# A change to a kernel

A Trainium2 kernel in raw Bass. Each change is traced through the code before it is run; then its result is given, and at the end why.

## The inputs

From the reference program:

~~~python
D_MODEL = 1024
BATCH = 1
SEQ = 256
DEPTH = 2
N_HEADS = 8
HEAD_DIM = D_MODEL // N_HEADS
ROT_DIM = HEAD_DIM // 4
ROPE_THETA = 500000.0
D_FF = ((8 * D_MODEL // 3 + 255) // 256) * 256
MOBA_BLOCK = 256
MOBA_TOPK = 3
MOBA_Q_CHUNK = 64
SB_Q_BLOCK = 128
N_A_LAYERS = DEPTH // 2
N_B_LAYERS = DEPTH - N_A_LAYERS
DEEPNORM_ALPHA = (2.0 * DEPTH) ** 0.25
DEEPNORM_BETA = (8.0 * DEPTH) ** -0.25
LN_EPS = 1e-5
N_SUB = 3
NEG_INF = -1e30
kernel_name = 'yoco_moba_stickbreak_macaron_deepnorm_adaln'
_drawn_inputs = setup_inputs
def setup_inputs(seed: int = 0) -> dict:
    key = jax.random.key(seed)
    ks = jax.random.split(key, 14)
    d, f = D_MODEL, D_FF
    nrm = jax.random.normal
    return {
        'x': nrm(ks[0], (BATCH, SEQ, d), jnp.float32),
        'c': nrm(ks[1], (BATCH, d), jnp.float32),
        'w_ada': nrm(ks[2], (DEPTH, d, 3 * N_SUB * d), jnp.float32) * (0.1 * d ** -0.5),
        'b_ada': nrm(ks[3], (DEPTH, 3 * N_SUB * d), jnp.float32) * 0.01,
        'ln_g': 1.0 + 0.02 * nrm(ks[4], (DEPTH, N_SUB, d), jnp.float32),
        'ln_b': 0.02 * nrm(ks[5], (DEPTH, N_SUB, d), jnp.float32),
        'w_ffn_in': nrm(ks[6], (DEPTH, 2, d, 2 * f), jnp.float32) * d ** -0.5,
        'w_ffn_out': nrm(ks[7], (DEPTH, 2, f, d), jnp.float32) * (f ** -0.5 * DEEPNORM_BETA),
        'w_qkv_a': nrm(ks[8], (N_A_LAYERS, d, 3 * d), jnp.float32) * d ** -0.5,
        'w_q_b': nrm(ks[9], (N_B_LAYERS, d, d), jnp.float32) * d ** -0.5,
        'w_kv_ada': nrm(ks[10], (d, 2 * d), jnp.float32) * (0.1 * d ** -0.5),
        'b_kv_ada': nrm(ks[11], (2 * d,), jnp.float32) * 0.01,
        'w_kv_b': nrm(ks[12], (d, 2 * d), jnp.float32) * d ** -0.5,
        'w_o': nrm(ks[13], (DEPTH, d, d), jnp.float32) * (d ** -0.5 * DEEPNORM_BETA),
    }
def setup_inputs(seed=0):
    import zlib
    import numpy as np
    out = dict(_drawn_inputs(seed))
    spreads = {}
    factors = {'b_ada': 8.0, 'b_kv_ada': 8.0}
    for name, (base, spread) in spreads.items():
        noise = np.random.default_rng([zlib.crc32(name.encode()), seed]).standard_normal(out[name].shape)
        drawn = base * np.exp(spread * noise) if base else spread * noise
        out[name] = __import__('jax').numpy.asarray(drawn.astype(out[name].dtype))
    for name, factor in factors.items():
        out[name] = (out[name] * factor).astype(out[name].dtype)
    return out
~~~

## The kernel

This version passes the check below. Parts that the changes do not touch are left out, as marked.

~~~python
from contextlib import ExitStack
import numpy as np
import concourse.bass as bass
from concourse import mybir
F32 = mybir.dt.float32
F32R = mybir.dt.float32r
BF16 = mybir.dt.bfloat16
ACT = mybir.ActivationFunctionType
ALU = mybir.AluOpType
AX = mybir.AxisListType
P = 128
D = 1024
SEQ = 256
KT = D // P
TT = SEQ // P
HEADS = 8
# ... lines 17 to 19 left out
STEPS = DFF // 256
# ... lines 21 to 24 left out
CH = 2048
RAW = 5
STAGED = 8
SPL = 5
MODS = 9
# ... lines 30 to 33 left out
N_QKV = N_FFN[0] + FFN_CHUNKS
N_WO = [N_QKV + 12, 0]
N_FFN[1] = N_WO[0] + 4
N_KV = N_FFN[1] + FFN_CHUNKS
N_FFN[2] = N_KV + 8
N_Q = N_FFN[2] + FFN_CHUNKS
N_WO[1] = N_Q + 4
N_FFN[3] = N_WO[1] + 4
N_ALL = N_FFN[3] + FFN_CHUNKS
KV = 2
ORDER = [(0, 0), (0, 1), (0, 3), (0, 4), (0, 6), (0, 7), (0, 2), (0, 5),
# ... lines 45 to 47 left out
BIAS_AT = [{0: 0, KV: MODS, 1: MODS + 2}[layer] + j for layer, j in ORDER]
def unit(layer, j):
    return ORDER.index((layer, j))
H_OF = [(unit(0, 0), unit(0, 1), None),
# ... lines 52 to 54 left out
        (unit(1, 0), unit(1, 1), None),
        (unit(1, 3), unit(1, 4), 3),
        (unit(1, 6), unit(1, 7), 4)]
GATE_OF = [unit(0, 2), unit(0, 5), unit(0, 8), unit(1, 2), unit(1, 5), unit(1, 8)]
# ... lines 59 to 66 stand in the diff
C_ALL = 768
NORM_OF_FFN = [0, 2, 3, 5]
LAST_CHUNK = [N_FFN[0] + FFN_CHUNKS - 1, N_WO[0] + 3, N_FFN[1] + FFN_CHUNKS - 1,
              N_FFN[2] + FFN_CHUNKS - 1, N_WO[1] + 3, N_FFN[3] + FFN_CHUNKS - 1]
# ... lines 71 to 108 left out
    loads, last, found = [0] * 4, [0] * 4, {}
    for u in range(2, UNITS):
        for row in range(8):
# ... lines 112 to 116 left out
ROW_AT = row_places()
FREED_BY = {unit(KV, 0): 1, unit(1, 3): 2, unit(1, 8): 4}
def build(nc, x, c, w_ada, b_ada, ln_g, ln_b, w_ffn_in, w_ffn_out, w_qkv_a, w_q_b,
          w_kv_ada, b_kv_ada, w_kv_b, w_o, consts, out):
    ctx = ExitStack()
    with ctx:
        def sb(name, shape, dt=F32):
            return ctx.enter_context(nc.sbuf_tensor(name, shape, dt))
        def sem(name):
            return ctx.enter_context(nc.semaphore(name))
        raw = sb("raw", [P, RAW, CH])
        w_hi = sb("w_hi", [P, SPL, CH], F32R)
        w_lo = sb("w_lo", [P, SPL, CH], F32R)
        ada = sb("ada", [P, 2, 1024])
        acc = sb("acc", [P, 1024])
        x_sb = sb("x_sb", [P, TT, D])
        hT_hi = sb("hT_hi", [P, KT, SEQ], F32R)
        hT_lo = sb("hT_lo", [P, KT, SEQ], F32R)
# ... lines 135 to 137 left out
        tmp = sb("tmp", [P, 1536])
        h_full = sb("h_full", [P, KT, P])
        gate = sb("gate", [P, D])
        g_row = sb("g_row", [P, D])
        b_row = sb("b_row", [P, D])
        qT = sb("qT", [P, HEADS, SEQ])
        kT = sb("kT", [P, HEADS, SEQ])
        v_sb = sb("v_sb", [P, TT, D])
        cst = sb("cst", [P, C_ALL])
        modT = sb("modT", [P, UNITS, KT])
        coef = sb("coef", [P, len(H_OF), 2, KT])
        rowsT = sb("rowsT", [P, 256])
        cond = sb("cond", [P, 8])
        total = sb("total", [P, 2 * TT])
        nmean = sb("nmean", [P, TT])
        sq = sb("sq", [P, TT])
        sd = sb("sd", [P, TT])
        rstd = sb("rstd", [P, TT])
# ... lines 156 to 160 left out
        eps_t = sb("eps_t", [P, 1])
        mx = sb("mx", [P, HEADS, 2])
        nmx = sb("nmx", [P, HEADS, 2])
        rs = sb("rs", [P, HEADS, 2])
# ... lines 165 to 171 stand in the diff
        strict = cst[:, C_STRICT:C_STRICT + P]
        keep = cst[:, C_KEEP:C_KEEP + P]
        ident_b, causal_b, strict_b = (masks[:, i, :] for i in range(3))
        cos_t = [cst[:, C_COS + ROT * t:C_COS + ROT * (t + 1)] for t in range(TT)]
        sin_t = [cst[:, C_SIN + ROT * t:C_SIN + ROT * (t + 1)] for t in range(TT)]
        silu_t = [tmp[:, 1024:1280], tmp[:, 0:256]]
        a_full = [tmp[:, 1280:1536], tmp[:, 256:512]]
        prob = tmp[:, 0:768].rearrange("p (j t) -> p j t", j=2)
        stick = tmp[:, :].rearrange("p (j t) -> p j t", j=4)
        sp_t = gate[:, 0:768].rearrange("p (j t) -> p j t", j=2)
        q_tok = [h_full[:, 4 * t:4 * t + 4, :].rearrange("p k n -> p (k n)") for t in range(TT)]
        rope_cos = [tmp[:, 1024 + 256 * t:1152 + 256 * t].rearrange("p (g r) -> p g r", g=4) for t in range(TT)]
        rope_sin = [tmp[:, 1152 + 256 * t:1280 + 256 * t].rearrange("p (g r) -> p g r", g=4) for t in range(TT)]
        z = qT[:, :, :].rearrange("p (t h) s -> p t (h s)", t=TT)
        ada_rows = [ada[:, 0, :], ada[:, 1, :], z[:, 0, :], z[:, 1, :]]
        h_fulls = [h_full[:, :, :], tmp[:, 0:1024].rearrange("p (k t) -> p k t", k=KT)]
        psum = ctx.enter_context(nc.psum_tensor("psum", [P, 8, 512], F32))
        gu = [psum[:, 0, :], psum[:, 1, :]]
        misc = [psum[:, 2, :], psum[:, 3, :]]
        misc2 = psum[:, 2:4, :].rearrange("p b n -> p (b n)")
        y = [psum[:, 4 + i, :] for i in range(4)]
        y_tok = [psum[:, 4 + 2 * t:6 + 2 * t, :].rearrange("p b n -> p (b n)") for t in range(TT)]
        raw_in = [sem(f"raw_in{i}") for i in range(RAW)]
        w_hi_ready = sem("w_hi_ready")
# ... lines 196 to 203 stand in the diff
        acc_steps = sem("acc_steps")
        sums_hi_ready = sem("sums_hi_ready")
        sums_lo_ready = sem("sums_lo_ready")
        unit_out = sem("unit_out")
# ... lines 208 to 210 left out
        x_in = [sem(f"x_in{t}") for t in range(TT)]
# ... lines 212 to 216 left out
        rows_ready = sem("rows_ready")
# ... lines 218 to 223 left out
        coef_ready = sem("coef_ready")
# ... lines 225 to 233 left out
        head_kept = sem("head_kept")
# ... lines 235 to 253 left out
        yT_lo_ready = sem("yT_lo_ready")
# ... lines 255 to 264 left out
        def ada_view(w):
            return w.rearrange("(p k) n -> p k n", k=8)
        def inner_chunk(slot, w, start, half):
            to = slot.rearrange("p (k g n) -> p k g n", k=4, g=2)
            rows = rows_by_tile(w)[:, 4 * half:4 * half + 4, :]
            return [(to[:, :, g, :], rows[:, :, start + g * DFF:start + g * DFF + 256]) for g in range(2)]
        def columns_chunk(slot, w, start, half):
            to = slot.rearrange("p (k n) -> p k n", k=4)
            rows = rows_by_tile(w)[:, 4 * half:4 * half + 4, start:start + 512]
            return [(to[:, 2 * i:2 * i + 2, :], rows[:, 2 * i:2 * i + 2, :]) for i in range(2)]
        def rows_chunk(slot, w, start):
# ... lines 276 to 283 stand in the diff
            return w_hi[:, SPLIT[n][0], :]
        def lo_of(n):
            return w_lo[:, SPLIT[n][0], :]
        @block.sync
        def _(sp):
# ... lines 289 to 296 stand in the diff
                w_in, w_out = w_ffn_in[f // 2, f % 2], w_ffn_out[f // 2, f % 2]
                for s in range(STEPS):
                    n = IN_PAIR[f][s]
                    for half in range(2):
# ... lines 301 to 305 left out
                    if f == 0 and s == 2:
                        sp.dma_start(cst[:, P:], consts[:, P:]).then_inc(cst_in, 16)
# ... lines 308 to 312 left out
                        load(n + half, columns_chunk(slot_of(n + half), w, start, half))
            def load_wo(layer):
                for j in range(4):
                    n = N_WO[layer] + j
# ... lines 317 to 349 stand in the diff
            load_wo(0)
            load_ffn(1)
            load_pairs(KV_PAIRS, w_kv_b, (D, 0, 512, D + 512))
            load_ffn(2)
# ... lines 354 to 356 left out
            for t in range(TT):
                for half in range(2):
                    sp.wait_ge(x_ready, 2 * 5 + 2 * t + half + 1)
                    cols = slice(half * (D // 2), (half + 1) * (D // 2))
                    sp.dma_start(out[0, t * P:(t + 1) * P, cols], x_sb[:, t, cols]).then_inc(out_done, 16)
            sp.wait_ge(out_done, 64)
        @block.gpsimd
        def _(pool):
            def load_unit(u):
                layer, j = ORDER[u]
                w, b = (w_kv_ada, b_kv_ada) if layer == KV else (w_ada[layer], b_ada[layer])
                if u in GATE_OF:
# ... lines 369 to 371 left out
                    nc.gpsimd.memset(gate[:, :], 0.0).then_inc(gate_cleared, 1)
                    pool.wait_ge(gate_cleared, g + 1)
                    pool.dma_start(gate[0:1, :], b[j * D:(j + 1) * D].rearrange("(a n) -> a n", a=1))\
                        .then_inc(bias_in, 16)
# ... lines 376 to 383 stand in the diff
                        .then_inc(ada_in[place], 16)
            for u in range(STAGED // 4, UNITS):
                load_unit(u)
        sums_hi, sums_lo = (h[:, 0:4, :].rearrange("p k t -> p (k t)") for h in (hT_hi, hT_lo))
# ... lines 388 to 391 left out
        def step_bank(f, s, t):
            return misc[t] if (f, s) == (0, 1) else gu[t]
        def unit_turned(f, s):
            return FIRST_UNIT[f] is not None and s % 2 == 0 and 1 < s < STEPS - 1
        def inner_bank(f, s, t):
            bank = gu[t] if s == STEPS - 1 or (f, s) == (0, 0) or (t == 0 and unit_turned(f, s)) else misc[t]
# ... lines 398 to 406 left out
        def turn_place(i, t, k):
# ... lines 408 to 410 left out
            else:
                bank, at = ((misc + y[0:2]) if t == 0 else (y[2:4] + misc))[pair], (k % 2) * P
            return bank[:, at:at + P]
        def value_bank(layer, h):
            return (misc if layer == 0 and h < 4 else gu)[h % 2][:, 0:SEQ]
# ... lines 416 to 427 left out
        def _(act):
            def split_hi(n):
                act.wait_ge(raw_in[n % RAW], 32 * (n // RAW + 1))
                if SPLIT[n][1] is not None:
                    act.wait_ge(w_used, used(SPLIT[n][1]))
                nc.scalar.activation(hi_of(n), slot_of(n), ACT.Copy).then_inc(w_hi_ready, 1)
# ... lines 434 to 488 left out
            def keep_unit(u, tiles=KT):
                act.wait_ge(unit_out, u - 1)
                for k in range(tiles):
                    src = misc[k // 4][:, (k % 4) * P:(k % 4 + 1) * P]
# ... lines 493 to 495 left out
            def gate_hi(i, last_use):
                act.wait_ge(w_used, used(last_use))
                act.wait_ge(acc_steps, MORE_STEPS + 8 * GATE_OF[i] + 8)
                nc.scalar.activation(sums_hi, acc[:, :], ACT.Copy).then_inc(sums_hi_ready, 1)
# ... lines 500 to 508 left out
            def h_pair(i, t, half):
                act.wait_ge(turned, turned_count(i, t, half))
                act.wait_ge(coef_ready, coef_count(i, half))
# ... lines 512 to 544 left out
            def keep_yT(layer, h):
                act.wait_ge(pv_ready, HEADS * layer + h + 1)
                nc.scalar.activation(yT_part(h, 0), value_bank(layer, h), ACT.Copy).then_inc(yT_hi_ready, 1)
            def keep_values(n, t, group):
                wait_tile(act, n, t)
                nc.scalar.activation(v_sb[:, t, 512 * group:512 * group + 512], gu[t], ACT.Copy).then_inc(tile_kept, 1)
# ... lines 551 to 553 left out
            def keep_heads(n, t, side, group, scale=1.0):
                act.wait_ge(tile_turned, tile_count(TURNED, n, t))
                nc.scalar.activation(side[:, 4 * group:4 * group + 4, t * P:(t + 1) * P],
                                     misc[t].rearrange("p (g t) -> p g t", g=4), ACT.Copy, scale=scale)\
                  .then_inc(head_kept, 1)
# ... lines 559 to 561 left out
            for r, w in enumerate((ln_g, ln_b)):
                act.dma_start(tmp[0:48, r * P:(r + 1) * P], w.rearrange("l s (k p) -> (l s k) p", p=P))\
                   .then_inc(rows_in, 16)
            for block_, row, b, first, rows in ((0, 0, b_ada[0], 0, 72), (0, 72, b_kv_ada, 0, 8),
                                                (1, 0, b_kv_ada, 8, 8), (1, 8, b_ada[1], 0, 72)):
                act.dma_start(tmp[row:row + rows, (2 + block_) * P:(3 + block_) * P],
                              b.rearrange("(k p) -> k p", p=P)[first:first + rows, :]).then_inc(rows_in, 16)
            act.wait_ge(c_in, 16)
            nc.scalar.activation(cond[:, :], cond[:, :], ACT.Silu).then_inc(cond_ready, 1)
            act.wait_ge(rows_turned, 1)
            nc.scalar.activation(rowsT[:, :], misc[1][:, 0:256], ACT.Copy).then_inc(rows_ready, 1)
            split_hi(0)
            for half in range(2):
                for t in range(TT):
# ... lines 576 to 582 stand in the diff
            n = N_QKV
            q0, k0, q1, k1, v0, v1 = QKV_PAIRS
            def soft_exp(h):
                act.wait_ge(nmax_ready, h + 1)
# ... lines 587 to 592 left out
            def keep_probT(h):
                act.wait_ge(probT_ready, h + 1)
                nc.scalar.activation(qT[:, h, :], y[2 + h % 2][:, 0:SEQ], ACT.Copy)
                nc.scalar.activation(kT[:, h, 0:P], y[2 + h % 2][:, SEQ:384], ACT.Copy).then_inc(probT_kept, 1)
# ... lines 597 to 600 left out
            keep_heads(q0, 0, qT, 0)
            split_hi(n + 4)
            keep_tile(k0, 0)
            keep_heads(q0, 1, qT, 0)
            split_hi(n + 5)
            keep_tile(k0, 1)
            keep_heads(k0, 0, kT, 0)
# ... lines 608 to 610 left out
            keep_heads(k0, 1, kT, 0)
# ... lines 612 to 614 left out
            keep_heads(q1, 0, qT, 1)
# ... lines 616 to 694 left out
            def stick_logs(h):
                act.wait_ge(z_ready, h + 1)
                if h >= 4:
                    act.wait_ge(pv_ready, HEADS + h - 3)
# ... lines 699 to 718 left out
            keep_heads(q1, 0, qT, 1, SCALE)
            split_hi(N_WO[1] + 2)
            keep_tile(q1, 1)
            for h in range(2, HEADS + 3):
                if h < HEADS:
                    stick_logs(h)
                if h <= HEADS + 1:
                    stick_weights(h - 2)
                if h == 2:
                    keep_heads(q1, 1, qT, 1, SCALE)
# ... lines 729 to 734 left out
                if h > HEADS:
                    split_hi(N_WO[1] + h - 6)
            split_hi(N_WO[1] + 5)
# ... lines 738 to 744 left out
        def _(dve):
            steps = [0]
            def own(instruction):
                steps[0] += 1
                instruction.then_inc(dve_step, 1)
                dve.wait_ge(dve_step, steps[0])
            def split_lo(n):
# ... lines 752 to 768 stand in the diff
                if q == 0 and 0 in rows:
                    if u == 2:
                        dve.wait_ge(start_sums, 2)
                    else:
                        dve.wait_ge(unit_out, u - 2)
                for r in rows:
                    place, loads, _ = ROW_AT[u, 2 * q + r]
                    part = ada_rows[place]
                    dve.wait_ge(ada_in[place], 16 * loads)
                    factor = cond[:, 2 * q + r:2 * q + r + 1]
                    if q == 0 and r == 0:
                        if u not in GATE_OF:
                            nc.vector.tensor_scalar(acc[:, :], part, factor, None, ALU.mult)\
                              .then_inc(acc_steps, 1)
                            continue
                        dve.wait_ge(bias_in, 16 * GATE_OF.index(u) + 16)
                        base = gate[:, :]
                    else:
                        dve.wait_ge(acc_steps, MORE_STEPS + 8 * u + 2 * q + r)
                        base = acc[:, :]
                    nc.vector.scalar_tensor_tensor(out=acc[:, :], in0=part, scalar=factor, in1=base,
# ... lines 790 to 799 stand in the diff
            def coefficients(i):
                shift, scale, norm_i = H_OF[i]
                dve.wait_ge(mod_ready, kept(scale))
                a, b = coef[:, i, 0, :], coef[:, i, 1, :]
                both = modT[:, shift:scale + 1, :]
                own(nc.vector.tensor_tensor(both, both, biasT[:, BIAS_AT[shift]:BIAS_AT[scale] + 1, :], ALU.add))
                if norm_i is None:
                    nc.vector.tensor_copy(b, modT[:, shift, :])
                    nc.vector.tensor_scalar_add(a, modT[:, scale, :], 1.0).then_inc(coef_ready, 1)
                    return
                g_t = lnT[:, 0, norm_i * KT:(norm_i + 1) * KT]
                b_t = lnT[:, 1, norm_i * KT:(norm_i + 1) * KT]
                own(nc.vector.scalar_tensor_tensor(out=b, in0=modT[:, scale, :], scalar=1.0, in1=b_t,
                                                   op0=ALU.add, op1=ALU.mult))
                own(nc.vector.tensor_tensor(b, b, modT[:, shift, :], ALU.add))
                nc.vector.scalar_tensor_tensor(out=a, in0=modT[:, scale, :], scalar=1.0, in1=g_t,
                                               op0=ALU.add, op1=ALU.mult).then_inc(coef_ready, 1)
            def inner(f, s, t):
# ... lines 818 to 820 left out
                nc.vector.tensor_tensor(a_full[t], step_bank(f, s, t)[:, 256:512], silu_t[t], ALU.mult).then_inc(a_ready, 1)
# ... lines 822 to 825 left out
            def ffn(f, operands, norm_before=None):
                n, i, first_unit = N_FFN[f], NORM_OF_FFN[f], FIRST_UNIT[f]
                def quarter(s, t):
                    at = 2 * s + t - 1
                    if at >= 16:
                        for row in ((0, 1, 2), (3, 4, 5), (6, 7), ())[at - 16]:
                            accumulate(GATE_OF[i], row // 2, (row % 2,))
# ... lines 833 to 886 left out
            def h_pair(i, t, half):
                dve.wait_ge(turned, turned_count(i, t, half))
                dve.wait_ge(coef_ready, coef_count(i, half))
# ... lines 890 to 906 left out
            def residual(i, t, half):
# ... lines 908 to 911 left out
                cols = slice(half * (D // 2), (half + 1) * (D // 2))
# ... lines 913 to 916 left out
            def mean(t):
                nc.vector.tensor_scalar(nmean[:, t:t + 1], total[:, 2 * t:2 * t + 1], total[:, 2 * t + 1:2 * t + 2],
                                        -1.0 / D, ALU.add, ALU.mult).then_inc(mean_ready, 1)
            def normalise(i, t):
                dve.wait_ge(sd_ready, 2 * i + t + 1)
                own(nc.vector.reciprocal(rstd[:, t:t + 1], sd[:, t:t + 1]))
                for half in range(2):
                    part = z[:, t, half * (D // 2):(half + 1) * (D // 2)]
                    nc.vector.tensor_scalar(part, part, nmean[:, t:t + 1], rstd[:, t:t + 1],
                                            ALU.add, ALU.mult).then_inc(xn_ready, 1)
            def x_scaled(i, t):
                dve.wait_ge(ln_row_in, 32 * (i + 1))
                dve.wait_ge(xn_ready, 4 * i + 2 * t + 2)
                nc.vector.tensor_tensor(x_sb[:, t, :], z[:, t, :], g_row[:, :], ALU.mult).then_inc(x_scaled_done, 1)
            def x_shifted(i, t):
                dve.wait_ge(x_scaled_done, 2 * i + t + 1)
                nc.vector.tensor_tensor(x_sb[:, t, :], x_sb[:, t, :], b_row[:, :], ALU.add).then_inc(x_ready, 1)
# ... lines 934 to 946 left out
            def last_norm(i):
                def centred(t):
                    nc.vector.scalar_tensor_tensor(out=x_sb[:, t, :], in0=z[:, t, :], scalar=nmean[:, t:t + 1],
                                                   in1=g_row[:, :], op0=ALU.add, op1=ALU.mult).then_inc(centre_done, 1)
                def scaled(t):
                    dve.wait_ge(sd_ready, 2 * i + t + 1)
                    own(nc.vector.reciprocal(rstd[:, t:t + 1], sd[:, t:t + 1]))
                    dve.wait_ge(centre_done, t + 1)
                    for half in range(2):
                        cols = slice(half * (D // 2), (half + 1) * (D // 2))
                        nc.vector.scalar_tensor_tensor(out=x_sb[:, t, cols], in0=x_sb[:, t, cols],
                                                       scalar=rstd[:, t:t + 1], in1=b_row[:, cols],
                                                       op0=ALU.mult, op1=ALU.add).then_inc(x_ready, 1)
# ... lines 960 to 973 left out
            def keep_yT(layer, h):
                dve.wait_ge(yT_hi_ready, HEADS * layer + h + 1)
                nc.vector.tensor_tensor(yT_part(h, 1), value_bank(layer, h), yT_part(h, 0).bitcast(F32),
                                        ALU.subtract).then_inc(yT_lo_ready, 1)
            nc.vector.memset(eps_t[:, :], EPS)
            nc.vector.memset(neg_ones[:, :], -1.0)
            nc.vector.memset(one[:, :], 1.0)
# ... lines 981 to 1003 stand in the diff
            n = N_QKV
            q0, k0, q1, k1, v0, v1 = QKV_PAIRS
            def rope(pair, t):
# ... lines 1007 to 1014 left out
                nc.vector.tensor_tensor(rope_cos[t], x_rot, cos_t[t].unsqueeze(1).to_broadcast(wide), ALU.mult)
                own(nc.vector.tensor_tensor(rope_sin[t], x_rot, sin_t[t].unsqueeze(1).to_broadcast(wide), ALU.mult))
                nc.vector.tensor_tensor(to[:, :, 0:half], rope_cos[t][:, :, 0:half], rope_sin[t][:, :, half:ROT], ALU.subtract)
                nc.vector.tensor_tensor(to[:, :, half:ROT], rope_cos[t][:, :, half:ROT], rope_sin[t][:, :, 0:half], ALU.add)\
                  .then_inc(rope_done, 1)
            def soft_max(h):
                dve.wait_ge(score_ready, h + 1)
                nc.vector.reduce_max(mx[:, h, 0:1], y[h % 2][:, 0:P], AX.X)
                own(nc.vector.reduce_max(mx[:, h, 1:2], y[h % 2][:, P:384], AX.X))
                nc.vector.tensor_scalar(nmx[:, h, :], mx[:, h, :], -SCALE, None, ALU.mult).then_inc(nmax_ready, 1)
            def soft_scale(h):
                dve.wait_ge(exp_done, h + 1)
                own(nc.vector.reciprocal(rinv[:, h, :], rs[:, h, :]))
                nc.vector.tensor_scalar(prob[:, h % 2, 0:P], prob[:, h % 2, 0:P], rinv[:, h, 0:1], None, ALU.mult)
                nc.vector.tensor_scalar(prob[:, h % 2, P:384], prob[:, h % 2, P:384], rinv[:, h, 1:2], None,
                                        ALU.mult).then_inc(prob_ready, 1)
            gate_unit = GATE_OF[1]
# ... lines 1032 to 1106 left out
            coefficients(4)
# ... lines 1108 to 1118 left out
            n, gate_unit = N_Q, GATE_OF[4]
            split_lo(n + 2)
            accumulate(gate_unit, 0)
# ... lines 1122 to 1124 left out
            split_lo(N_WO[1])
            def stick_sums(h):
# ... lines 1127 to 1129 left out
                own(nc.vector.scalar_tensor_tensor(out=sp_t[:, h % 2, :], in0=y[h % 4][:, 0:384], scalar=0.0,
                                                   in1=stick[:, h % 4, :], op0=ALU.max, op1=ALU.add))
                nc.vector.tensor_tensor(sp_t[:, h % 2, 0:P], sp_t[:, h % 2, 0:P], keep, ALU.mult)
                nc.vector.tensor_tensor(sp_t[:, h % 2, SEQ:384], sp_t[:, h % 2, SEQ:384], keep, ALU.mult)\
                  .then_inc(keepsum_ready, 1)
            for h in range(HEADS + 3):
                if h < HEADS:
                    stick_sums(h)
                if h < 2:
# ... lines 1139 to 1155 stand in the diff
            last_norm(5)
        @block.tensor
        def _(pe):
            def three(dst, stat, mov, start, stop):
                (s_hi, s_lo), (m_hi, m_lo) = stat, mov
                nc.tensor.matmul(dst, s_hi, m_hi, start=start, stop=False)
                nc.tensor.matmul(dst, s_hi, m_lo, start=False, stop=False)
                return nc.tensor.matmul(dst, s_lo, m_hi, start=False, stop=stop)
# ... lines 1164 to 1177 left out
            def turn_x(i, t):
                for k in range(KT):
                    last = nc.tensor.transpose(turn_place(i, t, k), x_sb[:, t, k * P:(k + 1) * P], ident)
                last.then_inc(turned, 2)
            def turn_unit(u):
                pe.wait_ge(acc_steps, MORE_STEPS + 8 * u + 8)
                for k in range(KT):
                    last = nc.tensor.transpose(misc[k // 4][:, (k % 4) * P:(k % 4 + 1) * P],
                                               acc[:, k * P:(k + 1) * P], ident)
                last.then_inc(unit_out, 1)
            def spread_gate(i):
                pe.wait_ge(sums_lo_ready, i + 1)
                for half in range(2):
                    cols = slice(half * 512, (half + 1) * 512)
                    nc.tensor.matmul(misc[half], neg_ones_r[:, :], sums_hi[:, cols], start=True, stop=False)
                    last = nc.tensor.matmul(misc[half], neg_ones_r[:, :], sums_lo[:, cols], start=False, stop=True)
                last.then_inc(unit_out, 1)
            def stay_busy(times):
                for _ in range(times):
                    nc.tensor.matmul(gu[0][:, 0:256], zeros[:, 0:P], zeros[:, :], start=True, stop=True)
            def wide(n, t, h=None, between=(None, None)):
                at_k, other = between
                for k in range(KT):
# ... lines 1201 to 1207 left out
                    last = three(gu[t], h_tok(k, t), w_half(n, k), k == 0, k == KT - 1)
# ... lines 1209 to 1212 left out
            def half_tile(s, t, half):
                n = IN_PAIR[0][s]
                pe.wait_ge(w_lo_ready, half_of(n, half) + 1)
                for k in range(4 * half, 4 * half + 4):
                    if k % 2 == 0:
                        pe.wait_ge(h_lo_ready, split_count(0, t, k // 2))
                    last = three(step_bank(0, s, t), h_tok(k, t), w_half(n, k), k == 0, k == KT - 1)
                if t == 1:
# ... lines 1221 to 1237 stand in the diff
            def add_rows(n, operand, t, halves=(0, 1), first=False, last=False):
                for half in halves:
                    for j in range(2):
                        hi, lo = operand(j, t)
                        m, dst = w_rows(n, j, half), y[2 * t + half]
                        nc.tensor.matmul(dst, hi, m[0], start=first and j == 0, stop=False)
                        nc.tensor.matmul(dst, hi, m[1], start=False, stop=False)
                        end = nc.tensor.matmul(dst, lo, m[0], start=False, stop=last and j == 1)
                return end
            def last_rows(chunks, operands, ready, i, between=None):
                for half in range(2):
                    for c in (1, 2):
# ... lines 1250 to 1253 left out
                        if half == 0 and c == 1 and between is not None:
                            between()
# ... lines 1256 to 1264 left out
            def lead(n, i):
                wide(n, 0, H_AFTER_NORM[i], between=(6, lambda: turn_normed(i, 1)))
# ... lines 1267 to 1275 left out
            def ffn(f, norm_before=None):
                first_unit, h, pairs = FIRST_UNIT[f], H_OF_FFN[f], IN_PAIR[f]
                if f == 0:
# ... lines 1279 to 1290 left out
                    add_rows(o, inner(0), 1, first=True).then_inc(w_used, 1)
# ... lines 1292 to 1300 left out
                for s in range(2 if f == 0 else 1, STEPS):
# ... lines 1302 to 1325 left out
                    add_rows(o, inner(s - 1), 1, first=s == 1).then_inc(w_used, 1)
# ... lines 1327 to 1330 left out
                last_rows([out_chunk(f, s) for s in steps], [inner(s) for s in steps],
                          lambda c, t: inner_done(f, STEPS - 3 + c, t), i,
                          between=lambda: turn_inner(f, STEPS - 1, 1))
            def turn_tile(n, t):
# ... lines 1335 to 1339 left out
                if count > 2:
                    pe.wait_ge(head_kept, count - 2)
                for g in range(4):
                    last = nc.tensor.transpose(misc[t][:, g * P:(g + 1) * P], q_tok[t][:, g * P:(g + 1) * P], ident)
                last.then_inc(tile_turned, 1)
            def project(n, t, between=(None, None)):
                pe.wait_ge(tile_kept, 2 * PROJECTIONS.index(n) - 2 + t + 1)
                wide(n, t, between=between)
            def weigh_values(layer, h, first, second):
                if layer == 0:
                    pe.wait_ge(probT_kept, h + 1)
                if h >= 2:
                    pe.wait_ge(yT_lo_ready, HEADS * layer + h - 1)
                dst = value_bank(layer, h)
                nc.tensor.matmul(dst, v_sb[:, 0, h * DH:(h + 1) * DH], first, start=True, stop=False)
                nc.tensor.matmul(dst[:, P:SEQ], v_sb[:, 1, h * DH:(h + 1) * DH], second, start=False, stop=True)\
# ... lines 1356 to 1358 left out
            def output_rows(layer, j, tiles=(0, 1)):
                pe.wait_ge(yT_lo_ready, HEADS * layer + 2 * j + 2)
                pe.wait_ge(w_lo_ready, N_WO[layer] + j + 1)
                for t in tiles:
# ... lines 1363 to 1371 stand in the diff
            for r in range(2):
                last = nc.tensor.transpose(misc[1][:, 48 * r:48 * r + 48], tmp[0:48, r * P:(r + 1) * P],
                                           ident[0:48, 0:48])
            for block_ in range(2):
                last = nc.tensor.transpose(misc[1][:, 96 + 80 * block_:176 + 80 * block_],
# ... lines 1377 to 1404 stand in the diff
                if h >= 2:
                    pe.wait_ge(exp_done, h - 1)
                s = y[h % 2]
                nc.tensor.matmul(s[:, 0:P], qT[:, h, 0:P], kT[:, h, 0:P], start=True, stop=False)
                nc.tensor.matmul(s[:, 0:P], ident_b, causal_b, start=False, stop=True)
                nc.tensor.matmul(s[:, P:384], qT[:, h, P:SEQ], kT[:, h, :], start=True, stop=False)
# ... lines 1411 to 1454 left out
            pe.wait_ge(head_kept, 8)
# ... lines 1456 to 1491 left out
            pe.wait_ge(head_kept, 12)
# ... lines 1493 to 1496 left out
            project(q1, 0, between=(3, lambda: (turn_tile(q0, 0), turn_tile(q0, 1))))
            def stick_scores(h):
                pe.wait_ge(head_kept, 12 + 2 * (h // 4) + 2)
                s = y[h % 4]
                nc.tensor.matmul(s[:, 0:SEQ], kT[:, h, 0:P], qT[:, h, :], start=True, stop=True)
                nc.tensor.matmul(s[:, SEQ:384], kT[:, h, P:SEQ], qT[:, h, P:SEQ], start=False, stop=True,
                                 skip_group_check=True).then_inc(z_ready, 1)
            def stick_log_weights(h):
                pe.wait_ge(keepsum_ready, h + 1)
                s, first, second = y[h % 4], sp_t[:, h % 2, 0:SEQ], sp_t[:, h % 2, SEQ:384]
                for dst, stat, mov in ((s[:, 0:SEQ], tri, first), (s[:, P:SEQ], neg_ones[:, :], second),
                                       (s[:, SEQ:384], tri, second), (s[:, 0:P], ident_b, strict_b),
                                       (s[:, SEQ:384], ident_b, strict_b)):
                    last = nc.tensor.matmul(dst, stat, mov, start=False, stop=True, skip_group_check=True)
                last.then_inc(stick_ready, 1)
            for h in range(HEADS + 3):
                if h < HEADS:
                    stick_scores(h)
                if h == 1:
                    project(q1, 1, between=(4, lambda: turn_tile(q1, 0)))
                if h == 2:
                    turn_tile(q1, 1)
                if 2 <= h <= HEADS + 1:
                    stick_log_weights(h - 2)
                if h == 3:
                    pe.wait_ge(tile_kept, tile_count(PROJECTIONS, q1, 1))
                if h >= 3:
# ... lines 1524 to 1532 stand in the diff
def shape_constants():
    row, col = np.arange(P)[:, None], np.arange(P)[None, :]
    a = np.zeros((P, C_ALL), np.float32)
    a[:, C_ID:C_ID + P] = row == col
    a[:, C_TRI:C_TRI + P] = np.where(row >= col, -1.0, 0.0)
    a[:, C_CAUSAL:C_CAUSAL + P] = np.where(col > row, -1e30, 0.0)
    a[:, C_STRICT:C_STRICT + P] = np.where(row >= col, -1e30, 0.0)
    a[:, C_KEEP:C_KEEP + P] = row < col
    half = ROT // 2
    freq = np.power(np.float32(500000.0), -np.arange(half, dtype=np.float32) * np.float32(2.0) / np.float32(ROT))
    angle = np.arange(SEQ, dtype=np.float32)[:, None] * freq.astype(np.float32)[None, :]
    for t in range(TT):
# ... lines 1545 to 1548 left out
def kernel(**inputs):
# ... lines 1550 to 1560 left out
    args.append(nc.dram_tensor("out", (1, SEQ, D), F32, kind="ExternalOutput").ap())
# ... lines 1562 to 1564 left out
~~~

## The check

Each version is built for the chip and then run in the instruction-level simulator with its race detector on. The run must end, and the outputs must be finite and agree with the reference within bounds. A version can fail by a data race, a semaphore race, a deadlock, NaN or inf, wrong values, a read of memory that it has not written, or a refusal by the build. The simulator fills memory that was never written with NaN and refuses most reads of bytes that still belong to an earlier tile.

## Change 1, to the kernel above

~~~diff
--- before.py
+++ after.py
@@ -59,8 +59,8 @@
 def kept(u):
     return sum(v not in GATE_OF for v in range(2, u + 1))
 FIRST_UNIT = [unit(0, 3), unit(KV, 0), unit(1, 3), None]
-START_PRODUCTS = (32, 28, 16)
-MORE_STEPS = 8
+START_PRODUCTS = (24, 36, 16)
+MORE_STEPS = 1
 GATE_W = [0.5, 1.0, 0.5, 0.5, 1.0, 0.5]
 C_ID, C_TRI, C_CAUSAL, C_STRICT, C_KEEP, C_COS, C_SIN = (
     0, 128, 256, 384, 512, 640, 704)
@@ -165,7 +165,7 @@
         rinv = sb("rinv", [P, HEADS, 2])
         lnT = rowsT[:, 0:96].rearrange("p (r n) -> p r n", r=2)
         biasT = rowsT[:, 96:256].rearrange("p (u k) -> p u k", k=KT)
-        acc0 = tmp[:, 1024:1536]
+        acc0 = tmp[:, 512:1536]
         ident = cst[:, C_ID:C_ID + P]
         tri = cst[:, C_TRI:C_TRI + P]
         causal = cst[:, C_CAUSAL:C_CAUSAL + P]
@@ -196,8 +196,7 @@
         w_lo_ready = sem("w_lo_ready")
         w_used = sem("w_used")
         ada_in = [sem(f"ada_in{i}") for i in range(4)]
-        staged_in = [sem(f"staged_in{i}") for i in range(STAGED + 2)]
-        staged_used = sem("staged_used")
+        staged_in = [sem(f"staged_in{i}") for i in range(STAGED + 1)]
         start_sums = sem("start_sums")
         bias_in = sem("bias_in")
         gate_cleared = sem("gate_cleared")
@@ -276,8 +275,11 @@
             to = slot.rearrange("p (j n) -> p j n", j=2)
             return [(to[:, j:j + 1, :], rows_by_tile(w[start + j * P:start + (j + 1) * P, :])) for j in range(2)]
         def staged(m):
-            place = (qT, kT, v_sb)[m % 4][:, :, :].rearrange("p a n -> p (a n)") if m % 4 < 3 else raw[:, 4, :]
-            return place.rearrange("p (r n) -> p r n", r=4)
+            if m < 3:
+                return (qT, kT, v_sb)[m][:, :, :].rearrange("p a n -> p (a n)").rearrange("p (k n) -> p k n", k=2)
+            if m < 7:
+                return raw[:, m - 2, :].rearrange("p (k n) -> p k n", k=2)
+            return ada[:, :, :]
         def slot_of(n):
             return raw[:, n % RAW, :]
         def hi_of(n):
@@ -289,8 +291,8 @@
             def load(n, parts):
                 if n >= RAW:
                     sp.wait_ge(w_lo_ready, n - RAW + 1)
-                elif n == 4:
-                    sp.wait_ge(acc_steps, 24)
+                elif n >= 1:
+                    sp.wait_ge(acc_steps, 2 * (n + 2) + 2)
                 for dst, src in parts:
                     sp.dma_start(dst, src).then_inc(raw_in[n % RAW], 16)
             def load_ffn(f):
@@ -317,33 +319,25 @@
                     load(n, rows_chunk(slot_of(n), w_o[layer], 256 * j))
             sp.dma_start(cond[:, :], c.rearrange("a (p k) -> p (a k)", k=8)).then_inc(c_in, 16)
             def load_staged(m):
-                unit_, rows, cols = m // 2 % 2, 4 * (m % 2), m // 4
-                src = ada_view(w_ada[0])[:, rows:rows + 4, D * unit_ + 512 * cols:D * unit_ + 512 * cols + 512]
-                if m >= 4:
-                    sp.wait_ge(acc_steps, 4 * (m - 3))
-                if m % 4 < 3:
+                src = ada_view(w_ada[0])[:, 2 * (m % 4):2 * (m % 4) + 2, D * (m // 4):D * (m // 4 + 1)]
+                if m < STAGED - 1:
                     sp.dma_start(staged(m), src).then_inc(staged_in[m], 16)
                 else:
-                    sp.dma_start(staged(m)[:, 0:2, :], src[:, 0:2, :]).then_inc(staged_in[m], 16)
-                    sp.dma_start(staged(m)[:, 2:4, :], src[:, 2:4, :]).then_inc(staged_in[8 + m // 4], 16)
+                    sp.dma_start(staged(m)[:, 0, :], src[:, 0, :]).then_inc(staged_in[m], 16)
+                    sp.dma_start(staged(m)[:, 1, :], src[:, 1, :]).then_inc(staged_in[m + 1], 16)
             def load_first(n):
                 load(n, inner_chunk(slot_of(n), w_ffn_in[0, 0], 256 * (n % 2), n // 2))
             def load_x(t):
                 sp.dma_start(x_sb[:, t, :], x[0, t * P:(t + 1) * P, :]).then_inc(x_in[t], 16)
+            load_first(0)
             load_staged(0)
-            load_staged(1)
             sp.dma_start(cst[:, 0:P], consts[:, 0:P]).then_inc(cst_in, 16)
+            for m in range(1, STAGED):
+                load_staged(m)
             load_x(0)
-            load_first(0)
-            load_staged(2)
             load_x(1)
-            load_staged(3)
             load_first(1)
-            load_staged(4)
-            load_staged(5)
-            load_staged(6)
             load_first(2)
-            load_staged(7)
             load_first(3)
             load_ffn(0)
             load_pairs(QKV_PAIRS, w_qkv_a[0], (0, D, 512, D + 512, 2 * D, 2 * D + 512))
@@ -376,8 +370,6 @@
                 for row in range(8):
                     place, _, free = ROW_AT[u, row]
                     pool.wait_ge(acc_steps, free if free else MORE_STEPS + 16)
-                    if (u, row) == (2, 2):
-                        pool.wait_ge(staged_used, 1)
                     if row == 2 and u in FREED_BY:
                         pool.wait_ge(x_scaled_done, 2 * FREED_BY[u] + 2)
                     pool.dma_start(ada_rows[place], ada_view(w)[:, row, j * D:(j + 1) * D])\
@@ -576,7 +568,7 @@
                     h_half(0, t, half)
                 if half == 0:
                     split_hi(1)
-                    split_hi(2)
+            split_hi(2)
             split_hi(3)
             ffn(0)
             norm(0, ACT.Exp, N_QKV + 2)
@@ -752,17 +744,23 @@
                 dve.wait_ge(w_hi_ready, n + 1)
                 nc.vector.tensor_tensor(lo_of(n), slot_of(n), hi_of(n).bitcast(F32), ALU.subtract)\
                   .then_inc(w_lo_ready, 1)
-            def start_rows(m, sums, first, first_step):
+            def start_rows(m):
+                sums = acc0 if m < 4 else acc[:, :]
                 dve.wait_ge(staged_in[m], 16)
-                for r in range(4):
-                    if m % 4 == 3 and r == 2:
-                        dve.wait_ge(staged_in[8 + m // 4], 16)
-                    row = 4 * (m % 2) + r
-                    factor, src = cond[:, row:row + 1], staged(m)[:, r, :]
-                    if first and r == 0:
+                for r in range(2):
+                    factor, src = cond[:, 2 * (m % 4) + r:2 * (m % 4) + r + 1], staged(m)[:, r, :]
+                    if m % 4 == 0 and r == 0:
                         nc.vector.tensor_scalar(sums, src, factor, None, ALU.mult).then_inc(acc_steps, 1)
                         continue
-                    dve.wait_ge(acc_steps, first_step + r)
+                    dve.wait_ge(acc_steps, 2 * m + r)
+                    if (m, r) == (STAGED - 1, 1):
+                        dve.wait_ge(staged_in[STAGED], 16)
+                        for half in range(2):
+                            cols = slice(512 * half, 512 * half + 512)
+                            nc.vector.scalar_tensor_tensor(out=sums[:, cols], in0=src[:, cols], scalar=factor,
+                                                           in1=sums[:, cols], op0=ALU.mult, op1=ALU.add)\
+                              .then_inc(acc_steps, 1)
+                        return
                     nc.vector.scalar_tensor_tensor(out=sums, in0=src, scalar=factor, in1=sums,
                                                    op0=ALU.mult, op1=ALU.add).then_inc(acc_steps, 1)
             def accumulate(u, q, rows=(0, 1)):
@@ -790,10 +788,10 @@
                                                    op0=ALU.mult, op1=ALU.add).then_inc(acc_steps, 1)
             def start_coefficients(half):
                 dve.wait_ge(start_sums, half + 1)
-                cols, sums = slice(4 * half, 4 * half + 4), misc[0] if half == 0 else y[2]
-                nc.vector.tensor_tensor(coef[:, 0, 1, cols], sums[:, 0:4], biasT[:, BIAS_AT[0], cols], ALU.add)
-                nc.vector.tensor_tensor(coef[:, 0, 0, cols], sums[:, 8:12], coef[:, 0, 0, cols], ALU.add)\
-                  .then_inc(coef_ready, 1)
+                cols = slice(4 * half, 4 * half + 4)
+                nc.vector.tensor_tensor(coef[:, 0, 1, cols], misc[0][:, cols], biasT[:, BIAS_AT[0], cols], ALU.add)
+                nc.vector.tensor_tensor(coef[:, 0, 0, cols], misc[0][:, 8 + 4 * half:12 + 4 * half],
+                                        coef[:, 0, 0, cols], ALU.add).then_inc(coef_ready, 1)
             def gate_lo(i):
                 dve.wait_ge(sums_hi_ready, i + 1)
                 nc.vector.tensor_tensor(sums_lo, acc[:, :], sums_hi.bitcast(F32), ALU.subtract).then_inc(sums_lo_ready, 1)
@@ -981,23 +979,20 @@
             nc.vector.memset(zeros[:, :], 0.0).then_inc(set_up, 1)
             dve.wait_ge(cond_ready, 1)
             dve.wait_ge(cond_ready, 1)
-            start_rows(0, acc0, True, 0)
-            start_rows(1, acc0, False, 4)
-            dve.wait_ge(rows_ready, 1)
-            own(nc.vector.tensor_scalar_add(coef[:, 0, 0, :], biasT[:, BIAS_AT[1], :], 1.0))
-            start_rows(2, acc[:, 0:512], True, 8)
             split_lo(0)
-            start_rows(3, acc[:, 0:512], False, 12)
-            start_coefficients(0)
+            for m in range(STAGED):
+                start_rows(m)
+                if m == 5:
+                    dve.wait_ge(rows_ready, 1)
+                    own(nc.vector.tensor_scalar_add(coef[:, 0, 0, :], biasT[:, BIAS_AT[1], :], 1.0))
+            for half in range(2):
+                start_coefficients(half)
             for t in range(TT):
                 h_half(0, t, 0)
             split_lo(1)
-            start_rows(5, acc0, True, 16)
-            split_lo(2)
-            start_rows(7, acc[:, 512:1024], True, 20)
-            start_coefficients(1)
             for t in range(TT):
                 h_half(0, t, 1)
+            split_lo(2)
             split_lo(3)
             ffn(0, (1,))
             norm(0)
@@ -1139,17 +1134,16 @@
                     x_shifted(3, h)
                 if h >= 3:
                     keep_yT(1, h - 3)
-                if h == 1:
-                    accumulate(gate_unit, 1)
-                if h in (4, 5, 7, 8):
-                    accumulate(gate_unit, 2 + h // 6, (h - 7 if h > 6 else h - 4,))
+                if h in (1, 3, 6):
+                    accumulate(gate_unit, (h + 1) // 2)
+                if h in (2, 5):
+                    split_lo(N_WO[1] + (h + 1) // 3)
+                if h > HEADS:
+                    split_lo(N_WO[1] + h - 6)
+                if h == 7:
+                    coefficients(6)
                 if h == 8:
                     gate_lo(4)
-                if h >= HEADS:
-                    split_lo(N_WO[1] + h - 7)
-                if h == 9:
-                    coefficients(6)
-            split_lo(N_WO[1] + 4)
             split_lo(N_WO[1] + 5)
             norm(4)
             ffn(3, (), norm_before=4)
@@ -1221,17 +1215,8 @@
                     last.then_inc(w_used, 1)
                 elif half == 1:
                     last.then_inc(first_tile, 1)
-            def sum_staged(m, dst, first):
-                pe.wait_ge(staged_in[m], 16)
-                for r in range(4):
-                    row = 4 * (m % 2) + r
-                    for k in range(4):
-                        last = nc.tensor.matmul(dst[:, k:k + 1], staged(m)[:, r, k * P:(k + 1) * P],
-                                                cond[:, row:row + 1], start=first and r == 0 and k == 0, stop=True,
-                                                skip_group_check=True)
-                last.then_inc(staged_used, 1)
-            def sum_start(sums, dst, first=False):
-                for k in range(4):
+            def sum_start(sums, dst, tiles, first=False):
+                for k in tiles:
                     last = nc.tensor.matmul(dst[:, k:k + 1], sums[:, k * P:(k + 1) * P], one[:, :],
                                             start=first and k == 0, stop=True, skip_group_check=True)
                 return last
@@ -1363,9 +1348,9 @@
                     end = add_rows(N_WO[layer] + j, heads_pair(j), t, first=j == 0)
                 if t == 1:
                     end.then_inc(w_used, 1)
-            def output_end(layer, between=None):
+            def output_end(layer):
                 last_rows([N_WO[layer] + j for j in (1, 2, 3)], [heads_pair(j) for j in (1, 2, 3)],
-                          lambda c, t: pe.wait_ge(yT_lo_ready, HEADS * layer + 4 + 2 * c), 3 * layer + 1, between)
+                          lambda c, t: pe.wait_ge(yT_lo_ready, HEADS * layer + 4 + 2 * c), 3 * layer + 1)
             pe.wait_ge(set_up, 1)
             pe.wait_ge(cst_in, 16)
             pe.wait_ge(rows_in, 96)
@@ -1377,28 +1362,24 @@
                                            tmp[0:80, (2 + block_) * P:(3 + block_) * P], ident[0:80, 0:80])
             last.then_inc(rows_turned, 1)
             pe.wait_ge(rows_ready, 1)
+            stay_busy(START_PRODUCTS[0])
             pe.wait_ge(acc_steps, 8)
-            sum_start(acc0, misc[0][:, 0:4], True)
+            sum_start(acc0, misc[0][:, 0:8], range(KT), True)
+            stay_busy(START_PRODUCTS[1])
+            pe.wait_ge(acc_steps, 16)
+            sum_start(acc, misc[0][:, 8:16], range(4)).then_inc(start_sums, 1)
             pe.wait_ge(x_in[0], 16)
             turn_x(0, 0)
-            stay_busy(START_PRODUCTS[0])
+            pe.wait_ge(acc_steps, 17)
+            sum_start(acc, misc[0][:, 8:16], range(4, KT)).then_inc(start_sums, 1)
             pe.wait_ge(x_in[1], 16)
             turn_x(0, 1)
-            stay_busy(START_PRODUCTS[1])
-            pe.wait_ge(acc_steps, 16)
-            sum_start(acc, misc[0][:, 8:12]).then_inc(start_sums, 1)
             stay_busy(START_PRODUCTS[2])
             for t in range(TT):
                 half_tile(0, t, 0)
-            sum_staged(4, y[2][:, 0:4], True)
-            sum_staged(6, y[2][:, 8:12], False)
-            pe.wait_ge(coef_ready, 1)
-            half_tile(1, 0, 0)
-            pe.wait_ge(acc_steps, 20)
-            sum_start(acc0, y[2][:, 0:4])
-            pe.wait_ge(acc_steps, 24)
-            sum_start(acc[:, 512:1024], y[2][:, 8:12]).then_inc(start_sums, 1)
-            half_tile(1, 1, 0)
+            pe.wait_ge(coef_ready, 2)
+            for t in range(TT):
+                half_tile(1, t, 0)
             ffn(0)
             def scores(h):
                 pe.wait_ge(head_kept, 4 * (h // 4) + 4)
@@ -1524,9 +1505,10 @@
                     pe.wait_ge(weight_ready, h - 2)
                     weigh_values(1, h - 3, stick[:, (h - 3) % 4, 0:SEQ], stick[:, (h - 3) % 4, SEQ:384])
             output_rows(1, 0)
+            pe.wait_ge(head_kept, 16)
+            spread_gate(4)
             output_rows(1, 1, (0,))
-            pe.wait_ge(head_kept, 16)
-            output_end(1, lambda: spread_gate(4))
+            output_end(1)
             ffn(3, 4)
 _INS = ["x", "c", "w_ada", "b_ada", "ln_g", "ln_b", "w_ffn_in", "w_ffn_out", "w_qkv_a", "w_q_b",
         "w_kv_ada", "b_kv_ada", "w_kv_b", "w_o"]
~~~

### Trace

1. The hunks in order.
- `START_PRODUCTS`, `MORE_STEPS` 8 to 1: every `acc_steps` threshold built from it moves.
- `acc0` becomes `tmp[:, 512:1536]`.
- `staged_in` has 9 entries; `staged_used` goes.
- `staged(m)`: qT, kT, v_sb, raw slots 1 to 4, then ada, each as [P, 2, 1024].
- `load`: chunks 1 to 4 wait on `acc_steps`.
- `load_staged` and the SP order are rewritten.
- Pool loses its `staged_used` wait.
- ACT: `split_hi(2)` moves after the half loop.
- DVE: new `start_rows`; `start_coefficients` reads only `misc[0]`; the start order is new.
- DVE stick loop: `accumulate`, `split_lo` and `coefficients(6)` move.
- PE: `sum_staged` goes, `sum_start` takes tiles, `output_end` loses `between`, and start and tail are reordered.

2. Does the step count agree with the constants? `start_rows(0)` gives steps 1 and 2, and m=3 ends at 8. m=4 starts acc at 9. For m=7, r=0 is step 15 and the two halves are 16 and 17. The first later unit is u=2; its r=1 waits `MORE_STEPS + 8 * u + 2 * q + r` = 1+16+1 = 18, which is 17 plus its own row 0. Only DVE is seen incrementing `acc_steps`. Inside, m=1 r=0 waits 2, and m=7 r=1 waits 15 before either half. The second half touches other columns than the first, so it needs only step 15. The counts agree.

3. Are staged places reused too early? Chunk n≥1 waits `2 * (n + 2) + 2`: n=1 waits 8, and raw slot 1 holds m=3, last read by step 8. n=2 waits 10 (m=4), n=3 waits 12 (m=5), n=4 waits 14 (m=6). Chunk 0 uses slot 0, which nothing stages into. Pool's first rows wait 17, after every read of ada (m=7) and qT (m=0). PE no longer reads staged data, so losing `staged_used` leaves no reader unguarded. The thresholds in `row_places` are left out.

4. Shapes and semaphores of the loads. `src` is [P, 2, 1024] for rows `2 * (m % 4)` and unit m//4, matching each view; qT is 8 by 256 = 2048. m=7 sends row 0 on `staged_in[7]` and row 1 on `staged_in[8]`, and DVE waits for each before that row. One increment of 16 per semaphore means no two loads share a count.

5. Can the start deadlock? SP issues chunk 0, all staged loads and x before its first `acc_steps` wait. DVE's `split_lo(0)` needs `split_hi(0)`, which follows `rows_ready`, which needs PE's row transposes; those need `set_up`, already given by DVE, and DMAs. No edge returns to DVE's later work. The wait for `rows_ready` at m=5 is likewise already fed.

6. Does the larger `acc0` collide in tmp? The row loads fill columns 0 to 512, and acc0 starts at 512. `h_fulls[1]` is `tmp[:, 0:1024]`, written at the start for h_half, which needs `coef_ready`. That needs `start_sums` 1, which PE raises after reading acc0; the Trainium skill (TensorE page) gives in-order matmul completion. acc is overwritten by u=2 only after `start_sums` 2. Both close.

7. PSUM flags. `sum_start(acc0, misc[0][:, 0:8], range(KT), True)` sets start at k=0 only, so columns 1 to 15 have clear bits and later writes overwrite. `stay_busy` writes `gu[0]`, another bank. The i=0 places of `turn_place` are left out; the earlier order also ran both turns between sums in `misc[0]` without destroying columns 0 to 4. Values would be right if accesses stay apart.

8. Are the two engines kept apart in `misc[0]`? PE runs `pe.wait_ge(acc_steps, 16)`, then `sum_start(acc, misc[0][:, 8:16], range(4)).then_inc(start_sums, 1)`. It then waits `x_in[0]`, turns x, waits `acc_steps` 17, and writes columns 12 to 15 of `misc[0]`. DVE, after issuing step 17, does `dve.wait_ge(start_sums, half + 1)` with half=0, so 1 is enough, and reads `misc[0][:, cols]` (0 to 3) and columns 8 to 11. The bytes are disjoint, but it is one bank and all 128 partitions.

9. Does anything order those two? PE's second sum waits only `x_in[0]` and `acc_steps` 17. `start_coefficients` increments `coef_ready`, which PE first waits on at `pe.wait_ge(coef_ready, 2)` or through `h_lo_ready` in half_tile, both later than the second sum. DVE's first read waits only for the first increment. With `x_in[0]` landed early, step 17 releases both engines at nearly the same moment; with x late, DVE reads first. Neither order is enforced. The Trainium skill's PSUM page says a TensorE write and a VectorE read on one bank and quadrant collide even at disjoint columns, and that the guard must go by bank. The replaced lines put the second half's sums in `y[2]`, bank 6, apart from `misc[0]`.

10. Later starts: half_tile(1) writes `misc[0]` and `misc[1]` after `coef_ready` 2, so both coefficient reads have ended. `split_hi(2)` and `split_lo(2)` keep chunk order on both engines, and half_tile(1) on half 0 needs only chunk 1.

11. The stick loop. `split_lo` covers N_WO[1]+1 at h=2, +2 at h=5, +3 at h=9, +4 at h=10, then +5; +0 is before the loop. ACT splits +2 before its loop, and +3 and +4 at h=9 and 10, so no wait runs backwards. `accumulate` takes q=1, 2, 3 at h=1, 3, 6, after q=0, and `gate_lo(4)` follows at h=8. The gate buffer's refill wait for the next gate is left out. `coefficients(6)` at h=7 depends on `mod_ready`, whose producer is left out.

12. The tail: `spread_gate(4)` writes `misc` after `head_kept` 16, when all head copies out of misc have ended, and needs `sums_lo_ready` 5 from DVE's h=8, which depends on nothing PE does later. Layer 1 value banks are gu, so misc is free.

13. Weighing: counts, buffers, shapes and waits hold where printed. The one fault is step 9, the second `sum_start` into `misc[0]` unordered with `start_coefficients(0)` reading the same bank. It is unordered by construction, although late x data may keep the two apart in time and no byte overlaps, so a pass remains possible. The forecast is a PSUM bank conflict.

Verdict before the run: it fails with a data race (chance of passing: 42 in 100).

### Result

The version failed with a data race.

~~~text
PsumBankConflict: PSUM bank conflict (core 0): DVE READ(psum) and the earlier PE WRITE(psum) both use PSUM bank 2, partitions 0-31, and nothing orders them: the earlier instruction is PE instruction #88 and engine DVE is only synchronized with PE instructions through #76.
Prior Instruction I-4441 :  PE Matmult out=[dt.float32@psum_set+1039:[[4096, 128], [1, 1]]] in=[dt.float32@one_set:[[1, 128], [1, 1]], dt.float32@acc_set+896:[[1024, 128], [1, 128]]] start_tensor_calc=False stop_tensor_calc=True tile_size=(128, 128) tile_position=(0, 0)  update:S[start_sums]++1
Current Instruction I-2468 : DVE TensorTensor wait:S[start_sums]>=1 out=[dt.float32@coef_set+8:[[112, 128], [1, 4]]] in=[dt.float32@psum_set+1024:[[4096, 128], [1, 4]], dt.float32@rowsT_set+96:[[256, 128], [1, 4]]] op=AluOpType.add 
~~~

## Trying a fix

Step 9 found this. PE #88, the last matmul of the `range(4, KT)` sum, writes bank 2 at psum column 1039; DVE waits `start_sums` 1, reached at PE #76, and reads columns 1024 to 1027. Both coefficient reads have to wait for both sums.

~~~diff
--- before.py
+++ after.py
@@ -788,5 +788,5 @@
                                                    op0=ALU.mult, op1=ALU.add).then_inc(acc_steps, 1)
             def start_coefficients(half):
-                dve.wait_ge(start_sums, half + 1)
+                dve.wait_ge(start_sums, 2)
                 cols = slice(4 * half, 4 * half + 4)
                 nc.vector.tensor_tensor(coef[:, 0, 1, cols], misc[0][:, cols], biasT[:, BIAS_AT[0], cols], ALU.add)
~~~

The second increment of `start_sums` sits on the last write of a sum into `misc[0]`, so both coefficient reads now follow every such write, and `half_tile(1)` still waits for `coef_ready` 2. No deadlock arises: PE reaches that increment with only `x_in[0]` and `acc_steps` 17. The risk lies in left-out lines: `turn_place` for i=0, because `turn_x(0, 1)` may now overlap `h_half`, and the row thresholds of the later units. A pass is the likelier outcome. Chance of passing: 80 in 100.

The patched version passed the check.

The run confirms that the `misc[0]` conflict was the fault and shows no second one; the patched version was not run on a chip. The patch cures it but gives up the early half 0 read beside `turn_x(0, 0)`. "have to wait" is too strong: a separate bank for the late sums would also do. "with only `x_in[0]` and `acc_steps` 17" holds only between the two increments; PE earlier waits on, among others, `rows_ready`. "may now overlap" names no new risk from the patch: it only raises a wait, and DVE's `h_half` already followed the second increment of `start_sums` in change 1.

## Why change 1 failed

The rule is the one from the Trainium skill's PSUM page: accesses of two engines must be ordered by bank and quadrant, even at disjoint columns. Before the change the second half's sums went to `y[2]`, and `half_tile(1, 0, 0)` entered `misc[0]` only after `coef_ready` 1. That page measured wrong reads and `PSUM_COLLISION` for this pairing, so on a chip the run can go wrong when the two overlap in time (not run).

The trace in hindsight. The forecast was right, and for the right cause. Steps 8 and 9 decided it.

Step 7 is false in "columns 0 to 4": the earlier `misc[0][:, 0:4]` is columns 0 to 3. Step 6 makes the same slip in "columns 0 to 512": the row loads end at column 511, just below `acc0`, so its conclusion stands. Step 13 is false in "so a pass remains possible" on the ground of late x data: the check asks for an enforced order, whatever the timing.

Steps 3 (`row_places`), 6 (who else writes `h_fulls[1]`), 7 (`turn_place` for i=0) and 11 (`mod_ready`, the gate refill) rested on left-out lines; the patched version's pass supports them in the simulator. The trace named no second fault, and none showed.

To carry over. When a sum is split into parts that raise one semaphore in turn, check whether the reader released by the first part shares a PSUM bank and quadrant with the writer of the next; disjoint columns do not separate them.
